# A change to a kernel

A Trainium2 kernel in raw Bass. Each change is traced through the code before it is run; then its result is given, and at the end why.

## The inputs

From the reference program:

~~~python
D_MODEL = 1024
BATCH = 1
SEQ = 256
DEPTH = 2
GRID_W = 64
RMS_EPS = 1e-6
LB_FLOOR = 1e-12
MASK_VALUE = -1e30
A_DK = 128
A_DV = A_DK
A_WIDTH = D_MODEL // 2
A_HEADS = A_WIDTH // A_DK
HGRN_CHUNK = 32
B_DH = 64
B_WIDTH = D_MODEL - A_WIDTH
B_HEADS = B_WIDTH // B_DH
NA_KR = 8
NA_KC = 16
C_CONFIGS = ((128, 1), (512, 4), (2048, 16))
C_GROUPS = len(C_CONFIGS)
C_DH = 64
C_WIDTH = D_MODEL // 2
C_HPG = C_WIDTH // C_DH
ATTN_BLOCK = 128
POOL_WINDOWS = (2, 4, 8, 16)
POOL_CH = D_MODEL - C_WIDTH
POOL_GC = POOL_CH // len(POOL_WINDOWS)
D_FF = ((8 * D_MODEL // 3 + 255) // 256) * 256
FFN_CONV = 3
EVEN_IN = 5 * A_WIDTH + 3 * B_WIDTH
ODD_IN = 3 * C_GROUPS * C_WIDTH + POOL_CH
MIX_W = D_MODEL
N_EVEN = (DEPTH + 1) // 2
N_ODD = DEPTH // 2
kernel_name = 'hybrid_hgrn2_natten_dilated_pool_encoder'
F32 = jnp.float32
_drawn_inputs = setup_inputs
def setup_inputs(seed: int = 0) -> dict:
    key = jax.random.key(seed)
    ks = jax.random.split(key, 20)
    nrm = lambda k, shape, s=1.0: s * jax.random.normal(k, shape, F32)
    return {
        'x': nrm(ks[0], (BATCH, SEQ, D_MODEL)),
        'c': nrm(ks[1], (BATCH, D_MODEL)),
        'ada_w': nrm(ks[2], (DEPTH, D_MODEL, 6 * D_MODEL), 0.5 * D_MODEL ** -0.5),
        'ada_b': nrm(ks[3], (DEPTH, 6 * D_MODEL), 0.02),
        'norm_mix_g': 1.0 + nrm(ks[4], (DEPTH, D_MODEL), 0.1),
        'norm_ffn_g': 1.0 + nrm(ks[5], (DEPTH, D_MODEL), 0.1),
        'even_w_in': nrm(ks[6], (N_EVEN, D_MODEL, EVEN_IN), D_MODEL ** -0.5),
        'even_w_out': nrm(ks[7], (N_EVEN, MIX_W, D_MODEL), MIX_W ** -0.5),
        'hgrn_lb_logits': nrm(ks[8], (N_EVEN, A_WIDTH)),
        'hgrn_norm_g': 1.0 + nrm(ks[9], (N_EVEN, A_DV), 0.1),
        'na_rpb': nrm(ks[10], (N_EVEN, B_HEADS, 2 * NA_KR - 1, 2 * NA_KC - 1), 0.1),
        'odd_w_in': nrm(ks[11], (N_ODD, D_MODEL, ODD_IN), D_MODEL ** -0.5),
        'odd_w_out': nrm(ks[12], (N_ODD, MIX_W, D_MODEL), MIX_W ** -0.5),
        'pool_w': nrm(ks[13], (N_ODD, len(POOL_WINDOWS), POOL_GC, POOL_GC), POOL_GC ** -0.5),
        'pool_scale': 1.0 + nrm(ks[14], (N_ODD, POOL_CH), 0.1),
        'ffn_w_up': nrm(ks[15], (DEPTH, D_MODEL, 2 * D_FF), D_MODEL ** -0.5),
        'ffn_conv_w': nrm(ks[16], (DEPTH, FFN_CONV, D_FF), FFN_CONV ** -0.5),
        'ffn_conv_b': nrm(ks[17], (DEPTH, D_FF), 0.02),
        'ffn_w_down': nrm(ks[18], (DEPTH, D_FF, D_MODEL), D_FF ** -0.5),
        'final_norm_g': 1.0 + nrm(ks[19], (D_MODEL,), 0.1),
    }
def setup_inputs(seed=0):
    import zlib
    import numpy as np
    out = dict(_drawn_inputs(seed))
    spreads = {}
    factors = {'hgrn_norm_g': 3.635, 'na_rpb': 8.0, 'pool_scale': 3.041, 'ffn_conv_b': 8.0}
    for name, (base, spread) in spreads.items():
        noise = np.random.default_rng([zlib.crc32(name.encode()), seed]).standard_normal(out[name].shape)
        drawn = base * np.exp(spread * noise) if base else spread * noise
        out[name] = __import__('jax').numpy.asarray(drawn.astype(out[name].dtype))
    for name, factor in factors.items():
        out[name] = (out[name] * factor).astype(out[name].dtype)
    return out
~~~

## The kernel

This version passes the check below. Parts that the changes do not touch are left out, as marked.

~~~python
from contextlib import ExitStack
import numpy as np
import concourse.bass as bass
from concourse import mybir
ALU = mybir.AluOpType
ACT = mybir.ActivationFunctionType
AX_X = mybir.AxisListType.X
F32 = mybir.dt.float32
F32R = mybir.dt.float32r
I32 = mybir.dt.int32
P = 128
D = 1024
T = 256
KT = D // P
TT = T // P
EPS = 1e-6
LB_FLOOR = 1e-12
BIG = 1e30
D_FF = 2816
FT = D_FF // P
GRID_W, NA_KR, NA_KC = 64, 8, 16
NA_HEADS, DH = 8, 64
A_HEADS = 4
C_GROUPS, C_HEADS = 3, 8
# ... lines 25 to 28 left out
RAW = 4
SPLIT = 2
EI, EO, UP0, DN0, OI, OO, UP1, DN1, UNITS = (0, 16, 20, 42, 53, 73, 77, 99, 110)
# ... lines 32 to 38 stand in the diff
RES = 4
ROW = T + 2 * T // RES
C_ID, C_MEAN, C_HMEAN, C_DIST = 0, 128, 256, 384
C_SLOPE = C_DIST + TT * ROW
C_NAT = C_SLOPE + 2 * C_HEADS
C_LVL = C_NAT + GRID_W
C_INV = C_LVL + 12 * SB
C_ONE = C_INV + 4 * T
C_FLIP = C_ONE + 1
C_EPS = C_FLIP + P
C_ALL = C_EPS + 1
V_C, V_ADAB = 0, 8
V_NMIX, V_NFFN, V_FIN, V_PSC, V_LB, V_HG, V_CB = 104, 120, 136, 144, 148, 152, 153
# ... lines 52 to 67 left out
        keys = np.concatenate([np.tile(RES * (key % 64) + key // 64, (P, 1)), np.tile(RES * np.arange(64), (P, 2)) + (2 * t + half)[:, None]], 1)
# ... lines 69 to 79 left out
    first = np.clip(c - NA_KC // 2, 0, GRID_W - NA_KC)
# ... lines 81 to 95 left out
def encoder(nc, x, c, ada_w, ada_b, norm_mix_g, norm_ffn_g, even_w_in, even_w_out, hgrn_lb_logits, hgrn_norm_g,
            na_rpb, odd_w_in, odd_w_out, pool_w, pool_scale, ffn_w_up, ffn_conv_w, ffn_conv_b, ffn_w_down,
            final_norm_g, consts_in, out):
    with ExitStack() as ctx:
        place = [(nc.sbuf_base + 63) // 64 * 64]
        def at(name, shape, dt, offset):
            return nc.alloc_sbuf_tensor_at(name, shape, dt, offset=offset)
# ... lines 103 to 109 left out
        def sem(name):
            return ctx.enter_context(nc.semaphore(name))
# ... lines 112 to 116 left out
        xT = sb("xT", [P, KT, T])
        h_hi = sb("h_hi", [P, KT, T], F32R)
        h_lo = sb("h_lo", [P, KT, T], F32R)
        work = sb("work", [P, KT, T])
        consts = sb("consts", [P, C_ALL])
# ... lines 122 to 126 left out
        lbt = sb("lbt", [P, 6, A_HEADS])
        stat = sb("stat", [P, 4, 4])
        poolw = sb("poolw", [P, 4, P])
        arena = place[0]
        assert arena + 69 * 1024 <= nc.sbuf_usable_end, (arena, nc.sbuf_usable_end)
        K = 1024
        squared = at("squared", [P, KT, T], F32, arena + 40 * K)
        ada_first = [at(f"ada_first{k}", [P, 2048], F32, arena + 8 * k * K)[:] for k in range(5)]
        ada_first += [ada_raw[:].rearrange("p s n -> p (s n)"), mod_acc[:, 2048:4096],
                      work[:].rearrange("p k t -> p (k t)")]
        x_tok = at("x_tok", [P, TT, D], F32, arena + 40 * K)
        rows_a = at("rows_a", [104, P], F32, arena + 48 * K)
        rows_b = at("rows_b", [93, P], F32, arena + 49 * K)
        rows_c = at("rows_c", [3 * FT, 2, P], F32, arena + 50 * K)
        nflip = at("nflip", [P, NA_HEADS, 6, GRID_W], F32, arena + 56 * K)
        ze = at("ze", [P, N_EI, 512], F32, arena)
        nbias = at("nbias", [P, NA_HEADS, 6, GRID_W], F32, arena + 32 * K)
        ns = at("ns", [P, 4, T], F32, arena + 44 * K)
        npt = at("npt", [P, 2, TT * P], F32, arena + 48 * K)
        ntok = at("ntok", [P, 2, P], F32, arena + 50 * K)
# ... lines 147 to 153 stand in the diff
        hid_lo = at("hid_lo", [P, FT, T], F32R, arena + 22 * K)
        conv = at("conv", [P, 2, T], F32, arena + 44 * K)
        gated = at("gated", [P, 2, T], F32, arena + 46 * K)
# ... lines 157 to 160 left out
        cs = at("cs", [P, 4, ROW], F32, arena + 40 * K)
        cpt = at("cpt", [P, 2, ROW], F32, arena + 46 * K)
        ctok = at("ctok", [P, 2, P], F32, arena + 49 * K)
# ... lines 164 to 166 left out
        pmean = at("pmean", [P, 4, T], F32, arena + 52 * K)
        y_tok = at("y_tok", [P, TT, D], F32, arena + 52 * K)
        acc = ctx.enter_context(nc.psum_tensor("acc", [P, 2, 512], F32))
        big = ctx.enter_context(nc.psum_tensor("big", [P, 4, 512], F32))
        aux = ctx.enter_context(nc.psum_tensor("aux", [P, 2, 512], F32))
        ident = consts[:, C_ID:C_ID + P]
        mean_w = consts[:, C_MEAN:C_MEAN + P]
        hmean_w = consts[:, C_HMEAN:C_HMEAN + P]
        qT = ze[:, 0:2, :].rearrange("p u n -> p (u n)")
        fT = [ze[:, 2:4, :].rearrange("p u n -> p (u n)"), ze[:, 4:6, :].rearrange("p u n -> p (u n)")]
        gT = ze[:, 8:10, :].rearrange("p u n -> p (u n)")
        s_ident, s_const, s_x, s_rows = sem("s_ident"), sem("s_const"), sem("s_x"), sem("s_rows")
        bias_turned, bias_kept = sem("bias_turned"), sem("bias_kept")
        s_bias, s_poolw, s_out = sem("s_bias"), sem("s_poolw"), sem("s_out")
        first_landed = [sem(f"first_landed{k}") for k in range(KT)]
        w_landed = [sem(f"w_landed{i}") for i in range(RAW)]
        s_hi, s_lo, w_used = sem("s_hi"), sem("s_lo"), sem("w_used")
        ada_landed = [sem(f"ada_landed{i}") for i in range(2)]
        ada_used, acc_zeroed, mod_summed, mod_ready = sem("ada_used"), sem("acc_zeroed"), sem("mod_summed"), sem("mod_ready")
        rows_turned, vecs_ready, x_turned, x_ready, cact_ready = (
            sem("rows_turned"), sem("vecs_ready"), sem("x_turned"), sem("x_ready"), sem("cact_ready"))
        gain_ready, norm_sq, norm_sum, rstd_ready, norm_mul, h_hi_ready, h_lo_ready = (
            sem("gain_ready"), sem("norm_sq"), sem("norm_sum"), sem("rstd_ready"), sem("norm_mul"), sem("h_hi_ready"),
            sem("h_lo_ready"))
        rms_ready, gla_rms = sem("rms_ready"), sem("gla_rms")
        z_evicted, x_updated, dve_chain = sem("z_evicted"), sem("x_updated"), sem("dve_chain")
        conv_mid, conv_taps, silu_ready, hid_ready, hid_hi_ready, hid_lo_ready = (
            sem("conv_mid"), sem("conv_taps"), sem("silu_ready"), sem("hid_ready"), sem("hid_hi_ready"),
            sem("hid_lo_ready"))
        scored, shifted, exp_done, turned, probs_kept, attended, out_taken, out_turned, out_placed = (
# ... lines 197 to 207 stand in the diff
            trips = count // unroll
            if trips > 1:
                with eng.Fori(0, trips) as i:
                    for j in range(unroll):
                        step(i, first + j)
            elif trips == 1:
                for j in range(unroll):
# ... lines 215 to 220 stand in the diff
            sp.dma_start(consts[:, C_ID:C_ID + P], consts_in[:, C_ID:C_ID + P]).then_inc(s_ident, 16)
            sp.dma_start(rows_a[0:8, :], c.rearrange("o (k p) -> (o k) p", p=P)).then_inc(s_rows, 16)
# ... lines 223 to 284 left out
        def _(pool):
# ... lines 286 to 289 left out
            def head(l, base):
                tile_in(l, 0, 0, 0, 0, base // 2)
                tile_in(l, 0, 1024, 1, 0, base // 2)
# ... lines 293 to 310 stand in the diff
            pool.wait_ge(h_lo_ready, NORM_AT[2] + KT)
            for to, frm in ((wrap_hi, h_hi), (wrap_lo, h_lo)):
# ... lines 313 to 323 stand in the diff
            link(pool.tensor_copy(pu[:, :, 8:8 + T], u))
            s2, s4, s8 = pw
            link(pool.tensor_tensor(s2[:, :, 1:272], pu[:, :, 0:271], pu[:, :, 1:272], ALU.add))
            link(pool.tensor_tensor(s4[:, 1:4, 2:271], s2[:, 1:4, 1:270], s2[:, 1:4, 3:272], ALU.add))
            link(pool.tensor_tensor(s8[:, 2:4, 4:269], s4[:, 2:4, 2:267], s4[:, 2:4, 6:271], ALU.add))
            link(pool.tensor_tensor(s4[:, 3, 8:264], s8[:, 3, 4:260], s8[:, 3, 12:268], ALU.add))
            for g, s in enumerate((s2, s4, s8, s4)):
# ... lines 331 to 337 stand in the diff
                if isinstance(i, int) and n >= UNITS:
                    return
                if not isinstance(i, int) or n >= SPLIT:
                    act.wait_ge(w_used, i * 4 + n - SPLIT + 1)
                act.wait_ge(w_landed[n % RAW], (i + n // RAW + 1) * 32)
                for half in (0, 1):
                    part = slice(half * UNIT // 2, (half + 1) * UNIT // 2)
                    nc.scalar.activation(w_hi[:, n % SPLIT, part], w_raw[:, n % RAW, part], ACT.Copy).then_inc(s_hi, 1)
            def squares(idx, first=0, last=KT):
                for k in range(first, last):
                    if idx == 0:
                        act.wait_ge(x_ready, k // 2 + 1)
                    else:
                        act.wait_ge(x_updated, KT * (idx - 1) + k + 1)
                    nc.scalar.activation(squared[:, k, :], xT[:, k, :], ACT.Square).then_inc(norm_sq, 1)
            def rms(idx):
                act.wait_ge(norm_sum, idx + 1)
                nc.scalar.activation(rstd[:], aux[:, 0, 0:T], ACT.Sqrt, bias=consts[:, C_EPS:C_EPS + 1]).then_inc(
                    rms_ready, 1)
            def norm(idx, shift):
                rms(idx)
                for k in range(KT):
                    act.wait_ge(norm_mul, idx * KT + k + 1)
                    nc.scalar.activation(h_hi[:, k, :], work[:, k, :], ACT.Identity,
                                         bias=shift[:, k:k + 1]).then_inc(h_hi_ready, 1)
# ... lines 363 to 379 left out
            def in_step(first, zbuf, scale):
                def step(i, n):
                    act.wait_ge(w_used, i * 4 + n + 1)
                    to = zbuf[:, bass.ds(i * 4 + (n - first), 1), :].rearrange("p u n -> p (u n)")
                    nc.scalar.activation(to, acc[:, (n - first) % 2, :], ACT.Copy, scale=scale).then_inc(z_evicted, 1)
                    split_hi(i, n + SPLIT)
                return step
# ... lines 387 to 401 left out
            def attend(base, scores, kept, tokens, placed):
                width = scores.shape[2]
                for s in range(STEPS + 7):
                    if s < STEPS:
                        act.wait_ge(shifted, base + s + 1)
                        nc.scalar.activation(scores[:, s % 4, :], scores[:, s % 4, :], ACT.Exp,
                                             bias=stat[:, s % 4, 1:2], accum_out=stat[:, s % 4, 2:3]).then_inc(exp_done, 1)
                    if 0 <= s - 2 < STEPS:
                        r = s - 2
                        act.wait_ge(turned, base + r + 1)
                        if r >= 2:
                            act.wait_ge(attended, base + r - 1)
                        nc.scalar.activation(kept[:, r % 2, :], aux[:, r % 2, 0:width], ACT.Copy).then_inc(probs_kept, 1)
                    if s >= 7 and (s - 6) % 2:
                        j = (s - 6) // 2
                        act.wait_ge(out_turned, base // 2 + j + 1)
                        nc.scalar.activation(placed(j), tokens(big[:, 3, 0:P]), ACT.Copy).then_inc(out_placed, 1)
# ... lines 419 to 462 left out
            for n in range(OI + 14, OI + 18):
# ... lines 464 to 472 left out
                ins.then_inc(z_evicted, 1)
                split_hi(0, n + SPLIT)
            for n in range(OI + 18, OI + N_OI):
                act.wait_ge(w_used, n + 1)
                nc.scalar.activation(zo[:, n - OI, :].rearrange("p (g b r) -> p g r b", g=2, r=RES),
# ... lines 478 to 490 stand in the diff
            squares(4)
            rms(4)
            act.wait_ge(y_turned, 1)
            nc.scalar.activation(y_tok[:, 0, :], big[:, 0:2, :].rearrange("p b n -> p (b n)"), ACT.Copy).then_inc(y_copied, 1)
        @block.vector
        def _(dve):
            chained = [0]
            def link(ins):
                chained[0] += 1
                ins.then_inc(dve_chain, 1)
                dve.wait_ge(dve_chain, chained[0])
            def split_lo(i, n):
                if isinstance(i, int) and n >= UNITS:
                    return
                for half in (0, 1):
                    part = slice(half * UNIT // 2, (half + 1) * UNIT // 2)
                    dve.wait_ge(s_hi, i * 8 + 2 * n + half + 1)
                    dve.tensor_tensor(w_lo[:, n % SPLIT, part], w_raw[:, n % RAW, part],
                                      w_hi[:, n % SPLIT, part].bitcast(F32), ALU.subtract).then_inc(s_lo, 1)
            def add_tile(k, q, slot, i2, t2):
                dve.wait_ge(ada_used, i2 * 2 + 2 * t2 + slot - 1)
                dve.wait_ge(ada_landed[slot], (i2 + t2 + 1 - ADA1 // 2) * 16)
                sums = mod_acc[:, q * 1024:(q + 1) * 1024]
                dve.scalar_tensor_tensor(out=sums, in0=ada_raw[:, slot, :], scalar=cact[:, bass.ds(k, 1)], in1=sums,
                                         op0=ALU.mult, op1=ALU.add).then_inc(ada_used, 1)
            def take_mods(e, l, first, count):
                dve.wait_ge(mod_summed, e + 1)
                cols = slice(V_ADAB + 48 * l + first, V_ADAB + 48 * l + first + count)
                dve.tensor_tensor(mods[:, l, first:first + count], aux[:, 1, 0:count], vecs[:, cols],
                                  ALU.add).then_inc(mod_ready, 1)
                dve.wait_ge(mod_ready, e + 1)
            def make_gain(idx, l, first, v):
                dve.scalar_tensor_tensor(out=gain[:, idx, :], in0=mods[:, l, first:first + KT], scalar=1.0,
                                         in1=vecs[:, v:v + KT], op0=ALU.add, op1=ALU.mult).then_inc(gain_ready, 1)
# ... lines 525 to 551 left out
            for k in range(KT):
# ... lines 553 to 555 left out
                else:
                    dve.wait_ge(ada_used, k)
                    dve.scalar_tensor_tensor(out=sums, in0=ada_first[k], scalar=cact[:, k:k + 1], in1=sums,
                                             op0=ALU.mult, op1=ALU.add).then_inc(ada_used, 1)
            take_mods(0, 0, 0, 16)
            make_gain(0, 0, 8, V_NMIX)
            norm(0, mods[:, 0, 0:8])
            split_lo(0, 0)
            split_lo(0, 1)
# ... lines 565 to 589 stand in the diff
                        j = r // 2
                        dve.wait_ge(exp_done, base + r + 1)
                        link(dve.reciprocal(stat[:, r % 4, 3:4], stat[:, r % 4, 2:3]))
                        dve.wait_ge(attended, base + r + 1)
                        if r % 2 == 0 and j >= 2:
                            dve.wait_ge(out_turned, base // 2 + j - 1)
                        dve.tensor_scalar(tok[:, j % 2, (r % 2) * DH:(r % 2 + 1) * DH], acc[:, r % 2, 0:DH],
                                          stat[:, r % 4, 3:4], None, ALU.mult).then_inc(out_taken, 1)
                    if s < STEPS:
                        dve.wait_ge(scored, base + s + 1)
                        if s >= 4:
                            dve.wait_ge(turned, base + s - 3)
                        link(shift(s, 2 * (s // 4) + s % 2, s // 2 % 2))
# ... lines 603 to 608 stand in the diff
                                                op0=ALU.mult, op1=ALU.add,
                                                in1=nbias[:, h, e:e + 4, :].rearrange("p e c -> p (e c)"))
            def dil_shift(s, h, t):
                for at0, at1, k in ((0, T, -slope(0, h)),
                                    (T, T + 64, consts[:, C_SLOPE + 2 * h:C_SLOPE + 2 * h + 1]),
                                    (T + 64, ROW, consts[:, C_SLOPE + 2 * h + 1:C_SLOPE + 2 * h + 2])):
                    col = C_DIST + t * ROW
# ... lines 616 to 641 stand in the diff
                dve.wait_ge(gla_done, s + 1)
                src = aux[:, n % 2, :].rearrange("p (b q) -> p b q", q=SB)
                if h == 0:
                    dve.tensor_copy(diag[:], src).then_inc(diag_taken, 1)
                else:
                    dve.wait_ge(diag_taken, n)
# ... lines 648 to 678 stand in the diff
                rows = slice(SB * q, SB * (q + 1))
                for t in range(TT):
                    ins = dve.tensor_copy(att[rows, :, t, t * P + SB * q:t * P + SB * (q + 1)],
                                          diag[rows].rearrange("p (h t) q -> p h t q", t=TT)[:, :, t, :])
            ins.then_inc(att_ready, 1)
# ... lines 684 to 700 left out
            def ffn(l, first_up, first_down, idx):
# ... lines 702 to 704 left out
                def up_step(adding):
                    def step(i, n):
# ... lines 707 to 722 left out
                        dve.tensor_tensor(hid_lo[:, bass.ds(i * 4 + u, 1), :].rearrange("p u n -> p (u n)"),
                                          hid[:, a, :],
                                          hid_hi[:, bass.ds(i * 4 + u, 1), :].rearrange("p u n -> p (u n)").bitcast(F32),
                                          ALU.subtract).then_inc(hid_lo_ready, 1)
                    return step
                if l == 0:
# ... lines 729 to 731 left out
                    take_mods(2, 1, 0, 16)
                    make_gain(2, 1, 8, V_NMIX + KT)
# ... lines 734 to 741 stand in the diff
            out_projection(0, EO)
            ffn(0, UP0, DN0, 1)
# ... lines 744 to 755 stand in the diff
            reciprocal_rms(4)
            for k in range(KT):
                dve.scalar_tensor_tensor(out=work[:, k, :], in0=xT[:, k, :], scalar=vecs[:, V_FIN + k:V_FIN + k + 1],
                                         in1=rstd[:], op0=ALU.mult, op1=ALU.mult).then_inc(y_ready, 1)
            dve.wait_ge(y_turned, 2)
            dve.tensor_copy(y_tok[:, 1, :], big[:, 2:4, :].rearrange("p b n -> p (b n)")).then_inc(y_copied, 1)
        @block.tensor
        def _(pe):
# ... lines 764 to 770 left out
            def feature_major(n, a, h_from=None):
                for g in (0, 1):
                    for k in range(KT):
                        if g == 0 and h_from is not None:
                            pe.wait_ge(h_lo_ready, h_from + k + 1)
                        cols = slice(k * 256 + g * P, k * 256 + (g + 1) * P)
# ... lines 777 to 779 left out
            def token_major(n, a, order=None):
                for t in range(TT):
                    for k in range(KT):
                        cols = slice(k * 256, (k + 1) * 256)
                        hk = order(k, t) if order else (h_hi[:, k, t * P:(t + 1) * P], h_lo[:, k, t * P:(t + 1) * P])
# ... lines 785 to 789 left out
            def units(first, start, count, form, freed, freed_base, fresh=2, h_from=None):
                def step(i, n):
                    split_ready(i, 2, n)
                    if not isinstance(i, int) or n - first >= fresh:
                        pe.wait_ge(freed, i * (2 * freed_per) + (freed_base + (n - first) * freed_per - freed_per))
                    form(n, (n - first) % 2, **({"h_from": h_from} if h_from is not None and n == start else {}))
                freed_per = 2 if freed is x_updated else 1
                head = min(count, max(0, first + fresh - start))
                for n in range(start, start + head):
                    step(0, n)
                stream(pe, start + head, count - head, 2, step)
            def norm_sum_of(idx, first=0, last=KT):
                for k in range(first, last):
                    pe.wait_ge(norm_sq, KT * idx + k + 1)
                    ins = pe.matmul(aux[:, 0, 0:T], mean_w, squared[:, k, :], start=(k == 0), stop=(k == KT - 1),
                                    skip_group_check=True)
                if last == KT:
                    ins.then_inc(norm_sum, 1)
            def mod_sum(e, tiles, count):
                pe.wait_ge(ada_used, tiles)
                for g in range(count):
                    ins = pe.matmul(aux[:, 1, g:g + 1], mod_acc[:, g * P:(g + 1) * P], consts[:, C_ONE:C_ONE + 1], start=True, stop=True)
                ins.then_inc(mod_summed, 1)
# ... lines 813 to 826 left out
                ins.then_inc(x_turned, 1)
            pe.wait_ge(s_const, 16)
            norm_sum_of(0)
# ... lines 830 to 846 stand in the diff
                        if s >= 3:
                            pe.wait_ge(shifted, base + s - 2)
                        scores_of(big[:, s % 3, :], 2 * (s // 4) + s % 2, s // 2 % 2).then_inc(scored, 1)
                    if 0 <= s - 2 < STEPS:
                        r = s - 2
                        pe.wait_ge(exp_done, base + r + 1)
                        if r >= 2:
                            pe.wait_ge(probs_kept, base + r - 1)
# ... lines 855 to 871 left out
            def nat_scores(bank, h, t):
                lane = slice((h % 2) * DH, (h % 2 + 1) * DH)
                cols = (h // 2 % 2) * T
                q = ze[lane, 10 + h // 4, cols + t * P:cols + (t + 1) * P]
                return pe.matmul(bank[:, 0:T], q, ze[lane, 12 + h // 4, cols:cols + T], start=True, stop=True)
            def nat_values(dst, probs, h, t):
                for kt in range(TT):
                    v = ze[:, 14 + h // 4, kt * T + (h % 4) * DH:kt * T + (h % 4 + 1) * DH]
                    ins = pe.matmul(dst, probs[:, kt * P:(kt + 1) * P], v, start=(kt == 0), stop=(kt == TT - 1))
# ... lines 881 to 890 stand in the diff
                        pe.wait_ge(diag_taken, n - 1)
                    for hd in range(A_HEADS):
# ... lines 893 to 916 left out
            for b in (0, 1):
                pe.wait_ge(gla_sq, 2 * b + 2)
                pe.matmul(aux[:, b, :], hmean_w, gq_l[:, 0, b * 512:(b + 1) * 512], start=True, stop=True).then_inc(
                    gla_mean, 1)
            def ffn(l, first_up, first_down, idx):
                norm_sum_of(idx, 6)
                units(first_up, first_up, N_UP, feature_major, hid_ready, l * FT, h_from=NORM_AT[idx])
                if l == 0:
                    pe.wait_ge(mod_ready, 2)
                    mod_sum(2, ADA3, 16)
                def down_unit(i, n):
# ... lines 928 to 943 stand in the diff
                    down_unit(0, n)
            pe.wait_ge(h_lo_ready, MIX_AT[0] + 2)
# ... lines 946 to 951 left out
            units(OI, OI, 12, feature_major, z_evicted, N_EI, h_from=NORM_AT[2])
            units(OI, OI + 12, 4, token_major, z_evicted, N_EI)
# ... lines 954 to 968 stand in the diff
                    f = g * 4 + h // 2
                    return zo[lane, first + f // 2, (f % 2) * T + tok0:(f % 2) * T + tok0 + tokens]
# ... lines 971 to 978 left out
            def dil_values(dst, probs, h, t):
# ... lines 980 to 982 left out
                for side in (0, 1):
                    v = zo[:, 14 + 2 * t + side, h * DH:(h + 1) * DH]
# ... lines 985 to 993 stand in the diff
                if u >= 1:
                    norm_sum_of(3, 2 * u - 2, 2 * u)
# ... lines 996 to 1019 left out
~~~

## The check

Each version is built for the chip and then run in the instruction-level simulator with its race detector on. The run must end, and the outputs must be finite and agree with the reference within bounds. A version can fail by a data race, a semaphore race, a deadlock, NaN or inf, wrong values, a read of memory that it has not written, or a refusal by the build. The simulator fills memory that was never written with NaN and refuses most reads of bytes that still belong to an earlier tile.

## Change 1, to the kernel above

~~~diff
--- before.py
+++ after.py
@@ -32,7 +32,7 @@
 N_EI, N_EO, N_UP, N_DN, N_OI, N_OO = 16, 4, FT, FT // 2, 20, 4
 ADA0, ADA1, ADA2, ADA3, ADAS = 0, 8, 40, 56, 88
 LEVELS = (1, 2, 4, 8, 16, 32, 64, 128)
-GLA_STEPS = [(0, 0)] + [(d, h) for d in (0, 1) for h in LEVELS]
+GLA_STEPS = [(0, 0)] + [(d, h) for h in LEVELS for d in (0, 1)]
 SMALL = [s for s, (_, h) in enumerate(GLA_STEPS) if h < 64]
 SB = 64
 STEPS = 16
@@ -147,7 +147,7 @@
         diag = at("diag", [P, A_HEADS * TT, SB], F32, arena + 20 * K)
         gk = at("gk", [P, 2, A_HEADS * T], F32, arena + 60 * K)
         att = at("att", [P, A_HEADS, TT, T], F32, arena + 32 * K)
-        gex = at("gex", [P, A_HEADS * T], F32, arena + 40 * K)
+        gex = [at("gex0", [P, A_HEADS * T], F32, arena + 40 * K)[:], at("gex1", [P, A_HEADS * T], F32, arena + 22 * K)[:]]
         gq_l = at("gq_l", [P, 2, A_HEADS * T], F32, arena + 44 * K)
         gk_l = at("gk_l", [P, 2, A_HEADS * T], F32, arena + 52 * K)
         hid_hi = at("hid_hi", [P, FT, T], F32R, arena)
@@ -197,11 +197,13 @@
             sem("scored"), sem("shifted"), sem("exp_done"), sem("turned"), sem("probs_kept"), sem("attended"),
             sem("out_taken"), sem("out_turned"), sem("out_placed"))
         wrapped = sem("wrapped")
-        lb_diff, lb_exp, gate_act, gla_ready, gla_done, diag_taken, att_copied, att_ready = (
-            sem("lb_diff"), sem("lb_exp"), sem("gate_act"), sem("gla_ready"), sem("gla_done"), sem("diag_taken"),
+        lb_diff, lb_exp, lb_ready, gate_act, gates_ready, gla_done, diag_taken, att_copied, att_ready = (
+            sem("lb_diff"), sem("lb_exp"), sem("lb_ready"), sem("gate_act"), sem("gates_ready"), sem("gla_done"), sem("diag_taken"),
             sem("att_copied"), sem("att_ready"))
         gla_out, gla_sq, gla_mean, gla_normed, gla_cleared = (
             sem("gla_out"), sem("gla_sq"), sem("gla_mean"), sem("gla_normed"), sem("gla_cleared"))
+        gla_ready = [sem("gla_ready_back"), sem("gla_ready_ahead")]
+        down_summed = sem("down_summed")
         pool_step, pool_mixed, pool_taken = sem("pool_step"), sem("pool_mixed"), sem("pool_taken")
         y_ready, y_turned, y_copied = sem("y_ready"), sem("y_turned"), sem("y_copied")
         def stream(eng, first, count, unroll, step):
@@ -215,6 +217,28 @@
                     step(0, first + j)
             for j in range(trips * unroll, count):
                 step(0, first + j)
+        def gla_level(eng, d, h, link):
+            inc, exc = fT[d], gex[d]
+            halves = lambda a: a.rearrange("p (b two h) -> p b two h", two=2, h=h)
+            qs, ks = (1, 0) if d == 0 else (0, 1)
+            n = LEVELS.index(h)
+            if n >= 1 or d == 0:
+                eng.wait_ge(gla_done, max(1, 2 * n + d))
+            q = eng.tensor_tensor(halves(gq_l[:, d, :])[:, :, qs, :], halves(qT)[:, :, qs, :],
+                                  halves(inc)[:, :, qs, :], ALU.mult)
+            if h == 1:
+                q.then_inc(gla_ready[d], 1)
+            else:
+                eng.tensor_tensor(halves(gk_l[:, d, :])[:, :, ks, :], halves(gk[:, d, :])[:, :, ks, :],
+                                  halves(exc)[:, :, ks, :], ALU.mult).then_inc(gla_ready[d], 1)
+            eng.wait_ge(gla_ready[d], n + 1 + (d == 0))
+            if h < 128:
+                edge = h - 1 if d == 0 else 0
+                nb = A_HEADS * T // (2 * h)
+                total = halves(inc)[:, :, qs, edge:edge + 1].to_broadcast([P, nb, h])
+                link(eng.tensor_tensor(halves(exc)[:, :, ks, :], halves(exc)[:, :, ks, :], total, ALU.mult))
+                before = halves(inc)[:, :, ks, edge:edge + 1].to_broadcast([P, nb, h])
+                link(eng.tensor_tensor(halves(inc)[:, :, qs, :], halves(inc)[:, :, qs, :], before, ALU.mult))
         block = ctx.enter_context(nc.Block())
         @block.sync
         def _(sp):
@@ -293,18 +317,39 @@
                 with pool.Fori(1, KT) as k:
                     for q in (0, 1):
                         tile_in(l, k, q * 1024, q, k, base // 2)
-            def rest(l, base):
-                with pool.Fori(0, KT) as k:
+            def rest(l, base, first=0, last=KT):
+                with pool.Fori(first, last) as k:
                     for q in range(4):
                         tile_in(l, k, 2048 + q * 1024, q % 2, k * 2, base // 2 + q // 2)
+            done = [0]
+            def link(ins):
+                done[0] += 1
+                ins.then_inc(pool_step, 1)
+                pool.wait_ge(pool_step, done[0])
             pool.wait_ge(mod_summed, 1)
             pool.memset(mod_acc[:], 0.0).then_inc(acc_zeroed, 1)
-            rest(0, ADA1)
+            rest(0, ADA1, 0, 6)
+            pool.wait_ge(lb_ready, 1)
+            pool.wait_ge(gate_act, 4)
+            for d in (0, 1):
+                for h in range(A_HEADS):
+                    cols = slice(h * T, (h + 1) * T)
+                    pool.tensor_scalar(fT[d][:, cols], fT[d][:, cols], lbt[:, 5, h:h + 1], lbt[:, 4, h:h + 1],
+                                       ALU.mult, ALU.add)
+                    ins = pool.tensor_scalar(gk[:, d, cols], gk[:, d, cols], lbt[:, 5, h:h + 1], None, ALU.mult)
+            ins.then_inc(gates_ready, 1)
+            pool.memset(gk_l[:], 0.0).then_inc(gla_cleared, 1)
+            rest(0, ADA1, 6, 8)
+            pool.wait_ge(out_placed, STEPS // 2)
+            pool.memset(gex[1], 1.0)
+            pool.memset(gq_l[:], 0.0).then_inc(gla_cleared, 1)
+            pool.wait_ge(gates_ready, 1)
+            pool.wait_ge(gla_cleared, 2)
+            pool.wait_ge(gate_act, 5)
+            for h in LEVELS:
+                gla_level(pool, 1, h, link)
             pool.wait_ge(mod_summed, 2)
             pool.memset(mod_acc[:], 0.0).then_inc(acc_zeroed, 1)
-            pool.wait_ge(out_placed, STEPS // 2)
-            pool.memset(gq_l[:], 0.0).then_inc(gla_cleared, 1)
-            pool.memset(gk_l[:], 0.0).then_inc(gla_cleared, 1)
             head(1, ADA2)
             pool.wait_ge(mod_summed, 3)
             pool.memset(mod_acc[:], 0.0).then_inc(acc_zeroed, 1)
@@ -313,11 +358,6 @@
                 pool.tensor_copy(to[:, :, 0:64], frm[:, :, 3 * 64:4 * 64].bitcast(F32)).then_inc(wrapped, 1)
                 pool.tensor_copy(to[:, :, 64:128], frm[:, :, 0:64].bitcast(F32)).then_inc(wrapped, 1)
             rest(1, ADA3)
-            done = [0]
-            def link(ins):
-                done[0] += 1
-                ins.then_inc(pool_step, 1)
-                pool.wait_ge(pool_step, done[0])
             pool.wait_ge(z_evicted, N_EI + N_OI)
             u = zo[:, 18:20, :].rearrange("p u (g t) -> p (u g) t", g=2)
             link(pool.memset(pu[:], 0.0))
@@ -331,7 +371,7 @@
                 link(pool.tensor_tensor(pmean[:, g, :], s[:, g, 8:8 + T], consts[:, C_INV + g * T:C_INV + (g + 1) * T],
                                         ALU.mult))
             pool.tensor_tensor(pmean[:], pmean[:], u, ALU.subtract).then_inc(pool_step, 1)
-        POOL_STEPS = 11
+        POOL_STEPS = 2 * (len(LEVELS) - 1) + 11
         @block.scalar
         def _(act):
             def split_hi(i, n):
@@ -478,13 +518,13 @@
                                      acc[:, n % 2 ^ OI % 2, :].rearrange("p (g r b) -> p g r b", g=2, r=RES),
                                      ACT.Copy).then_inc(z_evicted, 1)
                 split_hi(0, n + SPLIT)
+            by_residue = lambda a: a.rearrange("p (b r) -> p r b", r=RES)
+            attend(STEPS, cs, cpt, lambda a: a.rearrange("p (r b) -> p r b", r=2),
+                   lambda j: by_residue(work[:, j // 2, :])[:, 2 * (j % 2):2 * (j % 2) + 2, :])
             act.wait_ge(pool_mixed, 1)
             for g in range(4):
                 nc.scalar.activation(work[:, 4 + g, :], acc[:, g // 2, (g % 2) * T:(g % 2 + 1) * T], ACT.Copy,
                                      scale=vecs[:, V_PSC + g:V_PSC + g + 1]).then_inc(pool_taken, 1)
-            by_residue = lambda a: a.rearrange("p (b r) -> p r b", r=RES)
-            attend(STEPS, cs, cpt, lambda a: a.rearrange("p (r b) -> p r b", r=2),
-                   lambda j: by_residue(work[:, j // 2, :])[:, 2 * (j % 2):2 * (j % 2) + 2, :])
             mixed_hi(((out_placed, STEPS), (pool_taken, 4)))
             out_projection(OO, 3)
             ffn(1, UP1, DN1, 3)
@@ -565,25 +605,32 @@
             logits = vecs[:, V_LB:V_LB + A_HEADS]
             dve.tensor_tensor(lbt[:, 0, :], logits, logits, ALU.subtract).then_inc(lb_diff, 1)
             dve.wait_ge(acc_zeroed, 1)
-            def in_step(first, base):
+            def in_step(first, base, tile0, per):
                 def step(i, n):
                     split_lo(i, n + SPLIT)
-                    u = n - first
-                    for b in (0, 1):
-                        add_tile(i * 2 + u // 2, 2 * (u % 2) + b, b, i * 4, base // 2 + u)
+                    for tile in range(tile0 + per * (n - first), tile0 + per * (n - first + 1)):
+                        add_tile(i * per + tile // 4, tile % 4, tile % 2, i * 2 * per, base // 2 + tile // 2)
                 return step
-            stream(dve, EI, 8, 4, in_step(EI, ADA1))
+            def keep_bias(first, last):
+                for b in range(first, last):
+                    dve.wait_ge(bias_turned, b + 1)
+                    mask = consts[:, C_NAT:C_NAT + GRID_W].unsqueeze(1).to_broadcast([P, 8, GRID_W])
+                    dve.tensor_tensor(nbias[:].rearrange("p h e c -> p (h e) c")[:, 8 * b:8 * b + 8, :],
+                                      big[:, b % 4, :].rearrange("p (e c) -> p e c", c=GRID_W), mask,
+                                      ALU.add).then_inc(bias_kept, 1)
+            stream(dve, EI, 8, 4, in_step(EI, ADA1, 0, 1))
             dve.wait_ge(s_const, 16)
-            for b in range(6):
-                dve.wait_ge(bias_turned, b + 1)
-                mask = consts[:, C_NAT:C_NAT + GRID_W].unsqueeze(1).to_broadcast([P, 8, GRID_W])
-                dve.tensor_tensor(nbias[:].rearrange("p h e c -> p (h e) c")[:, 8 * b:8 * b + 8, :],
-                                  big[:, b % 4, :].rearrange("p (e c) -> p e c", c=GRID_W), mask,
-                                  ALU.add).then_inc(bias_kept, 1)
-            stream(dve, EI + 8, 8, 4, in_step(EI, ADA1))
-            take_mods(1, 0, 16, 32)
-            make_gain(1, 0, 32, V_NFFN)
-            def attend(base, scores, tok, shift):
+            keep_bias(0, 4)
+            stream(dve, EI + 8, 4, 4, in_step(EI + 8, ADA1, 8, 2))
+            keep_bias(4, 6)
+            stream(dve, EI + 12, 4, 4, in_step(EI + 8, ADA1, 8, 2))
+            dve.wait_ge(lb_exp, 1)
+            link(dve.reciprocal(lbt[:, 2, :], lbt[:, 1, :]))
+            link(dve.tensor_tensor(lbt[:, 3, :], lbt[:, 1, :], lbt[:, 2, :], ALU.mult))
+            link(dve.tensor_tensor(lbt[:, 0, :], lbt[:, 3, :], lbt[:, 3, :], ALU.subtract))
+            dve.tensor_scalar(lbt[:, 4, :], lbt[:, 0, :], LB_FLOOR, None, ALU.max)
+            dve.tensor_scalar(lbt[:, 5, :], lbt[:, 0, :], -1.0, 1.0, ALU.mult, ALU.add).then_inc(lb_ready, 1)
+            def attend(base, scores, tok, shift, beside=lambda s: None):
                 for s in range(STEPS + 4):
                     if s >= 4:
                         r = s - 4
@@ -603,6 +650,7 @@
                         link(dve.tensor_reduce(stat[:, s % 4, 0:1], scores[:, s % 4, :], AX_X, ALU.max))
                         dve.tensor_scalar(stat[:, s % 4, 1:2], stat[:, s % 4, 0:1], -1.0, None,
                                           ALU.mult).then_inc(shifted, 1)
+                    beside(s)
             def nat_shift(s, h, t):
                 e = 2 - 2 * t
                 return dve.scalar_tensor_tensor(out=ns[:, s % 4, :], in0=big[:, s % 3, 0:T], scalar=SCALE,
@@ -616,26 +664,17 @@
                     ins = dve.scalar_tensor_tensor(out=cs[:, s % 4, at0:at1], in0=consts[:, col + at0:col + at1],
                                                    scalar=k, in1=big[:, s % 3, at0:at1], op0=ALU.mult, op1=ALU.add)
                 return ins
-            attend(0, ns, ntok, nat_shift)
-            dve.wait_ge(lb_exp, 1)
-            link(dve.reciprocal(lbt[:, 2, :], lbt[:, 1, :]))
-            link(dve.tensor_tensor(lbt[:, 3, :], lbt[:, 1, :], lbt[:, 2, :], ALU.mult))
-            link(dve.tensor_tensor(lbt[:, 0, :], lbt[:, 3, :], lbt[:, 3, :], ALU.subtract))
-            dve.tensor_scalar(lbt[:, 4, :], lbt[:, 0, :], LB_FLOOR, None, ALU.max)
-            link(dve.tensor_scalar(lbt[:, 5, :], lbt[:, 0, :], -1.0, 1.0, ALU.mult, ALU.add))
-            dve.wait_ge(gate_act, 5)
-            dve.wait_ge(gla_cleared, 2)
-            for d in (0, 1):
-                for h in range(A_HEADS):
-                    cols = slice(h * T, (h + 1) * T)
-                    dve.tensor_scalar(fT[d][:, cols], fT[d][:, cols], lbt[:, 5, h:h + 1], lbt[:, 4, h:h + 1],
-                                      ALU.mult, ALU.add)
-                    ins = dve.tensor_scalar(gk[:, d, cols], gk[:, d, cols], lbt[:, 5, h:h + 1], None, ALU.mult)
-            link(ins)
+            def last_tiles(s):
+                if s >= 5 and s % 2:
+                    tile = 24 + (s - 5) // 2
+                    add_tile(tile // 4, tile % 4, tile % 2, 0, (ADA1 + tile) // 2)
+            attend(0, ns, ntok, nat_shift, last_tiles)
+            take_mods(1, 0, 16, 32)
+            make_gain(1, 0, 32, V_NFFN)
             dve.wait_ge(out_placed, STEPS // 2)
             for b in range(A_HEADS):
-                ins = dve.memset(big[:, b, :], 0.0)
-            link(ins)
+                dve.memset(big[:, b, :], 0.0)
+            link(dve.memset(gex[0], 1.0))
             def take_diag(s):
                 d, h = GLA_STEPS[s]
                 n = SMALL.index(s)
@@ -648,31 +687,15 @@
                     col = C_LVL + (d * 6 + LEVELS.index(h)) * SB
                     mask = consts[:, col:col + SB].bitcast(I32).unsqueeze(1).to_broadcast([P, A_HEADS * TT, SB])
                     dve.copy_predicated(diag[:], mask, src).then_inc(diag_taken, 1)
-            for s, (d, h) in enumerate(GLA_STEPS):
-                if s >= 2:
-                    dve.wait_ge(gla_done, s - 1)
-                if h == 0:
-                    dve.tensor_tensor(gk_l[:, 0, :], gk[:, 0, :], gk[:, 1, :], ALU.add).then_inc(gla_ready, 1)
-                    continue
-                inc, exc = fT[d], gex[:]
-                halves = lambda a: a.rearrange("p (b two h) -> p b two h", two=2, h=h)
-                qs, ks = (1, 0) if d == 0 else (0, 1)
-                dve.wait_ge(gla_ready, s)
-                if h == 1:
-                    link(dve.memset(exc, 1.0))
-                dve.tensor_tensor(halves(gq_l[:, s % 2, :])[:, :, qs, :], halves(qT)[:, :, qs, :],
-                                  halves(inc)[:, :, qs, :], ALU.mult)
-                dve.tensor_tensor(halves(gk_l[:, s % 2, :])[:, :, ks, :], halves(gk[:, d, :])[:, :, ks, :],
-                                  halves(exc)[:, :, ks, :], ALU.mult).then_inc(gla_ready, 1)
-                if h < 128:
-                    edge = h - 1 if d == 0 else 0
-                    nb = A_HEADS * T // (2 * h)
-                    total = halves(inc)[:, :, qs, edge:edge + 1].to_broadcast([P, nb, h])
-                    link(dve.tensor_tensor(halves(exc)[:, :, ks, :], halves(exc)[:, :, ks, :], total, ALU.mult))
-                    before = halves(inc)[:, :, ks, edge:edge + 1].to_broadcast([P, nb, h])
-                    link(dve.tensor_tensor(halves(inc)[:, :, qs, :], halves(inc)[:, :, qs, :], before, ALU.mult))
-                if s - 1 in SMALL:
-                    take_diag(s - 1)
+            dve.wait_ge(gates_ready, 1)
+            dve.wait_ge(gate_act, 5)
+            dve.wait_ge(gla_cleared, 2)
+            dve.tensor_tensor(gk_l[:, 0, :], gk[:, 0, :], gk[:, 1, :], ALU.add).then_inc(gla_ready[0], 1)
+            for n, h in enumerate(LEVELS):
+                gla_level(dve, 0, h, link)
+                for s in ([0] if n == 0 else [2 * n - 1, 2 * n]):
+                    if s in SMALL:
+                        take_diag(s)
             dve.wait_ge(att_copied, A_HEADS)
             dve.wait_ge(diag_taken, len(SMALL))
             for q in range(P // SB):
@@ -734,8 +757,8 @@
                 else:
                     stream(dve, first_up, N_UP, 4, up_step(False))
                 stream(dve, first_down, N_DN if l == 0 else N_DN - SPLIT, 4, lambda i, n: split_lo(i, n + SPLIT))
-                dve.wait_ge(w_used, first_down + N_DN)
                 for k in range(KT):
+                    dve.wait_ge(down_summed, 4 * l + k // 2 + 1)
                     dve.scalar_tensor_tensor(out=xT[:, k, :], in0=big[:, k // 2, (k % 2) * T:(k % 2 + 1) * T],
                                              scalar=mods[:, l, 40 + k:41 + k], in1=xT[:, k, :], op0=ALU.mult,
                                              op1=ALU.add).then_inc(x_updated, 1)
@@ -744,12 +767,11 @@
             norm(2, mods[:, 1, 0:8], order=lambda a: (a.rearrange("p (r b) -> p b r", r=RES),
                                                       a.rearrange("p (b r) -> p b r", r=RES)))
             dve.wait_ge(acc_zeroed, 3)
-            stream(dve, OI, 16, 4, in_step(OI, ADA3))
-            for n in range(OI + 16, OI + N_OI):
-                split_lo(0, n + SPLIT)
+            stream(dve, OI, 12, 4, in_step(OI, ADA3, 0, 2))
+            stream(dve, OI + 12, 8, 4, in_step(OI + 12, ADA3, 24, 1))
+            attend(STEPS, cs, ctok, dil_shift)
             take_mods(3, 1, 16, 32)
             make_gain(3, 1, 32, V_NFFN + KT)
-            attend(STEPS, cs, ctok, dil_shift)
             mixed_lo(1)
             out_projection(1, OO)
             ffn(1, UP1, DN1, 3)
@@ -830,17 +852,19 @@
             mod_sum(0, ADA1, 16)
             units(EI, EI, 6, feature_major, z_evicted, 0, h_from=NORM_AT[0])
             units(EI, EI + 6, 2, token_major, z_evicted, 0)
+            def turn_bias(first, last):
+                for b in range(first, last):
+                    if b >= 4:
+                        pe.wait_ge(bias_kept, b - 3)
+                    pe.matmul(big[:, b % 4, :], consts[:, C_FLIP:C_FLIP + P],
+                              nflip[:].rearrange("p h e c -> p (h e c)")[:, b * 512:(b + 1) * 512], start=True,
+                              stop=True).then_inc(bias_turned, 1)
             pe.wait_ge(s_bias, 16 * 2 * NA_HEADS)
-            for b in range(6):
-                if b >= 4:
-                    pe.wait_ge(bias_kept, b - 3)
-                pe.matmul(big[:, b % 4, :], consts[:, C_FLIP:C_FLIP + P],
-                          nflip[:].rearrange("p h e c -> p (h e c)")[:, b * 512:(b + 1) * 512], start=True,
-                          stop=True).then_inc(bias_turned, 1)
-            units(EI, EI + 8, 6, feature_major, z_evicted, 0)
+            turn_bias(0, 4)
+            units(EI, EI + 8, 4, feature_major, z_evicted, 0)
+            turn_bias(4, 6)
+            units(EI, EI + 12, 2, feature_major, z_evicted, 0)
             units(EI, EI + 14, 2, token_major, z_evicted, 0)
-            pe.wait_ge(mod_ready, 1)
-            mod_sum(1, ADA2, 32)
             def attend(base, width, scores_of, values_of, kept, tok):
                 for s in range(STEPS + 6):
                     if s < STEPS:
@@ -881,10 +905,13 @@
                 return ins
             pe.wait_ge(z_evicted, N_EI)
             attend(0, T, nat_scores, nat_values, npt, ntok)
+            mod_sum(1, ADA2, 32)
+            pe.wait_ge(mod_ready, 2)
             for s, (d, h) in enumerate(GLA_STEPS):
-                pe.wait_ge(gla_ready, s + 1)
-                queries = qT if h == 0 else gq_l[:, s % 2, :]
-                keys = gk_l[:, s % 2, :]
+                level = 0 if h == 0 else LEVELS.index(h)
+                pe.wait_ge(gla_ready[d], 1 if h == 0 else level + 1 + (d == 0))
+                queries = qT if h == 0 else gq_l[:, d, :]
+                keys = gk[:, d, :] if h == 1 else gk_l[:, d, :]
                 if h < SB:
                     n = SMALL.index(s)
                     if n >= 2:
@@ -928,16 +955,21 @@
                     split_ready(i, 2, n)
                     u = n - first_down
                     pe.wait_ge(hid_lo_ready, i * 4 + (l * FT + 2 * u + 2))
-                    for kk in (0, 1):
-                        hk = bass.ds(i * 4 + (2 * u + kk), 1)
-                        hh = [a[:, hk, :].rearrange("p u n -> p (u n)") for a in (hid_hi, hid_lo)]
-                        for g in range(KT):
+                    last = isinstance(i, int) and u == N_DN - 1
+                    order = [(kk, g) for g in range(KT) for kk in (0, 1)] if last else \
+                        [(kk, g) for kk in (0, 1) for g in range(KT)]
+                    for kk, g in order:
+                            hk = bass.ds(i * 4 + (2 * u + kk), 1)
+                            hh = [a[:, hk, :].rearrange("p u n -> p (u n)") for a in (hid_hi, hid_lo)]
                             cols = slice(kk * D + g * P, kk * D + (g + 1) * P)
                             ins = three(big[:, g // 2, (g % 2) * T:(g % 2 + 1) * T],
                                         (w_hi[:, n % SPLIT, cols], w_lo[:, n % SPLIT, cols]), hh,
                                         isinstance(i, int) and u == 0 and kk == 0 and g % 2 == 0,
-                                        isinstance(i, int) and u == N_DN - 1 and kk == 1)
-                    ins.then_inc(w_used, 1)
+                                        last and kk == 1)
+                            if last and g % 2 and kk:
+                                ins.then_inc(down_summed, 1)
+                    if not last:
+                        ins.then_inc(w_used, 1)
                 down_unit(0, first_down)
                 stream(pe, first_down + 1, N_DN - 3, 2, down_unit)
                 for n in range(first_down + N_DN - 2, first_down + N_DN):
@@ -954,15 +986,6 @@
             pe.wait_ge(wrapped, 4)
             units(OI, OI + 16, 2, lambda n, a: token_major(n, a, staggered), z_evicted, N_EI)
             units(OI, OI + 18, 2, feature_major, z_evicted, N_EI)
-            pe.wait_ge(mod_ready, 3)
-            mod_sum(3, ADAS, 32)
-            pe.wait_ge(z_evicted, N_EI + N_OI)
-            pe.wait_ge(s_poolw, 16)
-            pe.wait_ge(pool_step, POOL_STEPS)
-            for g in range(4):
-                ins = pe.matmul(acc[:, g // 2, (g % 2) * T:(g % 2 + 1) * T], poolw[:, g, :], pmean[:, g, :], start=True,
-                                stop=True)
-            ins.then_inc(pool_mixed, 1)
             def dil_scores(bank, h, t):
                 lane = slice((h % 2) * DH, (h % 2 + 1) * DH)
                 def rows(first, g, tok0, tokens):
@@ -985,9 +1008,15 @@
                     ins = pe.matmul(dst[64 * side:64 * side + 64, :], probs[:, T + 64 * side:T + 64 * side + 64], v,
                                     start=False, stop=True, skip_group_check=True)
                 return ins
-            pe.wait_ge(mod_ready, 4)
-            pe.wait_ge(pool_taken, 4)
+            pe.wait_ge(z_evicted, N_EI + N_OI)
             attend(STEPS, ROW, dil_scores, dil_values, cpt, ctok)
+            pe.wait_ge(s_poolw, 16)
+            pe.wait_ge(pool_step, POOL_STEPS)
+            for g in range(4):
+                ins = pe.matmul(acc[:, g // 2, (g % 2) * T:(g % 2 + 1) * T], poolw[:, g, :], pmean[:, g, :], start=True,
+                                stop=True)
+            ins.then_inc(pool_mixed, 1)
+            mod_sum(3, ADAS, 32)
             pe.wait_ge(h_lo_ready, MIX_AT[1] + 2)
             for u in range(N_OO):
                 units(OO, OO + u, 1, feature_major, x_updated, 16)
~~~

### Trace

1. The hunks, in order.
- `GLA_STEPS` now alternates directions within each level.
- `gex` becomes two buffers, at 40K and 22K of the arena.
- `lb_ready`, `gates_ready`, `down_summed` and two `gla_ready` semaphores are added.
- `gla_level` is added, run by vector for d=0 and by pool for d=1.
- Pool: `rest` is split 0..6 and 6..8; gate scaling, the fill of `gex[1]` and direction 1 are added, and the clears move up; `POOL_STEPS` becomes 25.
- Scalar: the second `attend` moves ahead of the pool eviction.
- Vector: `in_step` gets tile counts, bias keeping is split 4+2, the last eight tiles go into `attend`, and the GLA loop is cut to d=0.
- Vector, ffn: the wait on `w_used` becomes a wait per bank on `down_summed`.
- Tensor: `turn_bias` is split, `mod_sum(1)` and `mod_sum(3)` move, the last `down_unit` is reordered and signals `down_summed`, and the pool matmuls go after `attend`.

2. GLA counts. Step s = 1 + 2n + d for level n. Reuse of `gq_l[:, d]` needs step 2n-1+d done, so `gla_done` >= 2n+d; the code waits `max(1, 2 * n + d)`. `gla_ready[0]` gets 1 from the sum and one per level, so level n gives n+2. `gla_ready[1]` gives n+1. The tensor wait `level + 1 + (d == 0)` matches both. Each `gla_ready` semaphore has one incrementing engine.

3. Can the GLA loops block each other? Vector at level n has taken diagonals 0..2n-2 and waits for step 2n-1, which needs `diag_taken` >= 2n-2; that has been reached. Step 2n needs 2n-1, also reached. Pool level n waits 2n+1, meaning step 2n. At n=7 the counts are 14 and 15, steps that are not in `SMALL`. The loops advance.

4. Keys at h=1 are `gk[:, d, :]` unhalved. Is that wrong? The first factors are ones, the query half not in use is zero, and `copy_predicated` selects by mask at h=1. The values agree. `gk` is complete before `gates_ready`, which both engines await before their first `gla_ready`.

5. `gex[1]` spans 22K..26K, which is `ze` units 11 and 12, read by the first attention. Pool waits `pool.wait_ge(out_placed, STEPS // 2)` before the memset, so those reads are over. `gex[0]` at 40K lies on the end of `nbias`, read by vector itself earlier in linked instructions, whose completion it awaits. In-place updates of `inc` follow the engine's own `eng.wait_ge(gla_ready[d], ...)`, and the later ones are linked. On pool, where the Trainium skill's GPSIMD engine reference says consecutive instructions do not order the cores, a completion wait stands between as well.

6. Tiles. Units EI..EI+7 take tiles 0..7, EI+8..EI+15 take 8..23, and s=5,7,..,19 take 24..31, so 8+32 = 40 = `ADA2`. In the odd layer three trips of eight give 0..23, and two trips of four give 24..31. `k` in the last trip is 1 + 24//4 = 7. These agree with `rest`. The scalar lines that raise `gate_act` are left out; pool waits for 4 of them before loading tiles 24..31, so the verdict cannot lean on their place.

7. Bias. `turn_bias(4, 6)` waits `bias_kept` 1 and 2, and vector keeps 0..3 before its EI+8 stream. Bias 4 and 5 are kept before `split_lo` of EI+14, which tensor needs for unit EI+14, before `attend` writes `big`. Ordered.

8. Pool links: seven levels below 128 with two links each give 14, plus 11 is 25, as `POOL_STEPS`. Moving the pool matmuls after `attend` reuses `acc`; scalar's eviction precedes `mixed_hi` in its program, and tensor then waits on `h_lo_ready`. `mod_sum(3)` writes `aux[:, 1]`, while the next `aux` write printed is `aux[:, 0]`. No conflict is visible there.

9. The down projection. `last` holds for i=0, u=10. The order is g outer, kk inner, and an increment goes out at g=1,3,5,7 with kk=1: four per layer, matching `4 * l + k // 2 + 1`. The bank reads are therefore protected. `start` at u=0 is unchanged, and `stop` moves with `last`.

10. What of `w_used`? The block ends with `if not last:` and `ins.then_inc(w_used, 1)`. So unit DN0+10 = 52 raises `down_summed` but not `w_used`. Is that count replaced anywhere? After `down_unit(0, n)` the next printed statement is `pe.wait_ge(h_lo_ready, MIX_AT[0] + 2)`, outside ffn. The removed vector wait, `w_used` >= `first_down + N_DN` = 53 for l=0, shows that the base counted one per unit with nothing spare.

11. Follow the missing count. Units 0..51 have raised `w_used` to 52. Scalar's unchanged rule is `act.wait_ge(w_used, i * 4 + n - SPLIT + 1)`. Splitting unit 54 requires 53, which used to mean that unit 52 had finished. Now 53 comes only when unit OI=53 has run. Unit 53 needs `h_lo_ready` of norm 2, hence scalar's `h_hi` for it. Where scalar issues the split of 54 is left out; if it sits in the down loop, scalar blocks ahead of that norm and everything halts there.

12. Does the hang depend on that unseen place? Suppose that split is passed. Scalar evicts unit n of the odd projection after `w_used` >= n+1, still one unit late. For the last, n = OI+19 = 72, it waits for 73. After all units 0..72 the count is 72, since 52 added nothing. Tensor then stands at `pe.wait_ge(z_evicted, N_EI + N_OI)`, which needs 36, while only 35 evictions can have happened. The next increment of `w_used` belongs to unit OO=73, issued after the attention behind that wait. Tensor and scalar wait on each other for ever, whatever the timing.

13. Weighing. The GLA split, tile counts and bias split close on the printed lines; the pool reordering shows no conflict there, but some of its buffer addresses are left out, and the unseen `gate_act` place remains open. The dropped `w_used` increment in layer 0 is certain on every schedule and ends the run no later than the start of the second attention. The forecast is a deadlock, not a race or wrong values.

Verdict before the run: it deadlocks (chance of passing: 4 in 100).

### Result

The version deadlocked.

~~~text
DeadlockException: Deadlock detected!
simulate(): machine quiescent with 52 timeline(s) still parked — deadlock:
  core 0 I-1445: parked on SemWait { wait: SyncWait { sync_type: semaphore, id: 123, ant_name: Some("w_used"), wait_mode: sem_ge_imm, wait_value: Some(53), wait_reg: None }, receive_overhead_ns: 4 }
  core 0 I-3052: parked on SemWait { wait: SyncWait { sync_type: semaphore, id: 121, ant_name: Some("s_hi"), wait_mode: sem_ge_imm, wait_value: Some(109), wait_reg: None }, receive_overhead_ns: 7 }
  core 0 I-5827: parked on SemWait { wait: SyncWait { sync_type: semaphore, id: 136, ant_name: Some("norm_sq"), wait_mode: sem_ge_imm, wait_value: Some(17), wait_reg: None }, receive_overhead_ns: 29 }
[cut]
~~~

## Trying a fix

Steps 10 and 11 found it: I-1445 is the scalar wait for `w_used` 53 to split unit 54, and `s_hi` 109 and `norm_sq` 17 are its followers. Unit 52 must count. One increment per matmul suffices; `squares(4)` must also await unit 109's `hid_lo` reads.

~~~diff
--- before.py
+++ after.py
@@ -529,4 +529,5 @@
             out_projection(OO, 3)
             ffn(1, UP1, DN1, 3)
+            act.wait_ge(w_used, UNITS)
             squares(4)
             rms(4)
@@ -759,5 +760,8 @@
                 stream(dve, first_down, N_DN if l == 0 else N_DN - SPLIT, 4, lambda i, n: split_lo(i, n + SPLIT))
                 for k in range(KT):
-                    dve.wait_ge(down_summed, 4 * l + k // 2 + 1)
+                    if k < KT - 2:
+                        dve.wait_ge(down_summed, 3 * l + k // 2 + 1)
+                    else:
+                        dve.wait_ge(w_used, first_down + N_DN)
                     dve.scalar_tensor_tensor(out=xT[:, k, :], in0=big[:, k // 2, (k % 2) * T:(k % 2 + 1) * T],
                                              scalar=mods[:, l, 40 + k:41 + k], in1=xT[:, k, :], op0=ALU.mult,
@@ -967,8 +971,7 @@
                                         isinstance(i, int) and u == 0 and kk == 0 and g % 2 == 0,
                                         last and kk == 1)
-                            if last and g % 2 and kk:
+                            if last and g % 2 and kk and g < KT - 1:
                                 ins.then_inc(down_summed, 1)
-                    if not last:
-                        ins.then_inc(w_used, 1)
+                    ins.then_inc(w_used, 1)
                 down_unit(0, first_down)
                 stream(pe, first_down + 1, N_DN - 3, 2, down_unit)
~~~

Units 52 and 109 count again; `down_summed` rises three times per layer, and `w_used` 53 or 110 covers the fourth bank. `squared` at 40K overlaps `hid_lo` rows 20 and 21 at 42K to 44K, so the wait for 110 keeps `squares(4)` off them; in layer 0 the split of 54 comes first. The odd attention now runs beside the pooling, whose left-out buffer addresses are the main remaining risk. Chance of passing: 80 in 100.

The patched version passed the check.

The run confirms that the deadlock is gone and no race is reported; it was not run on a chip. The restored `w_used` increment of the last unit cures it; the `down_summed` edits only keep the last matmul of that unit to one increment, with `w_used` taking the place of the fourth. No run tested the `squares(4)` wait alone. "`squares(4)` must also await" is too wide: tiles 0 and 1 cover rows 18 and 19, which unit 108 has read; only tiles 2 and 3 meet unit 109's rows. The wait gives up the overlap of layer 1's early squares with that unit.

## Why change 1 failed

The deciding rule is one `w_used` per unit, the last included. It comes from the code's own wait numbers: scalar's `i * 4 + n - SPLIT + 1` and the vector wait on `first_down + N_DN` that the change removed. Before it, the unconditional `ins.then_inc(w_used, 1)` kept them true. A chip would hang as well: the waits are real semaphore waits, and the Trainium skill's page on debugging hangs names unsatisfiable waits as a cause.

The trace in hindsight. Steps 10 and 11 decided it. Step 11 left open where scalar splits 54, on left-out lines; the result settles that this split blocks first. The printed vector stream could have closed it: `split_lo` of 54 precedes the `xT` updates that norm 2 needs, so step 12's case, "Suppose that split is passed", cannot arise before unit 53. The `gate_act` doubt of steps 6 and 13 is settled as well: the wait on `norm_sq` lies past the GLA steps, which need `gates_ready`, and pool raises that only after its wait for 4.

Step 9 covers only the PSUM banks, not the SBUF bytes that the old vector wait on `w_used` also guarded. In layer 0 the split of 54 still guards them, ahead of the `xT` updates. In layer 1 the last split, of unit 109, waits only for 108, so the printed lines leave tiles 2 and 3 of `squares(4)` unordered against the last unit's reads. Left-out scalar lines may order them; the failing run stopped before layer 1 and shows nothing there. The patched version orders them by its own wait, so its pass does not show whether that wait was needed.

To carry over. When a completion increment is replaced by a finer one on another semaphore, recount every wait on the old semaphore on all engines, not only the wait that was rewritten. Check too which buffers the coarser wait protected.
